# A change to a kernel

A Trainium2 kernel in raw Bass. Each change is traced through the code before it is run; then its result is given, and at the end why.

## The inputs

From the reference program:

~~~python
D_MODEL = 1024
BATCH = 1
SEQ = 512
DEPTH = 1
SSM_HEADS = 16
SSM_HEAD_DIM = 64
SSM_WIDTH = SSM_HEADS * SSM_HEAD_DIM
SSM_GROUPS = 2
SSM_STATE = 128
CONV_WIDTH = 4
CHUNK = 128
CONV_DIM = SSM_WIDTH + 2 * SSM_GROUPS * SSM_STATE
ATT_HEADS = 16
ATT_HEAD_DIM = 64
ATT_WIDTH = ATT_HEADS * ATT_HEAD_DIM
Q_BLOCK = 128
MIX_WIDTH = SSM_WIDTH + ATT_WIDTH
D_FF = 4 * D_MODEL
SPLITS = [SSM_WIDTH,
          SSM_WIDTH + CONV_DIM,
          SSM_WIDTH + CONV_DIM + SSM_HEADS,
          SSM_WIDTH + CONV_DIM + SSM_HEADS + ATT_WIDTH,
          SSM_WIDTH + CONV_DIM + SSM_HEADS + 2 * ATT_WIDTH,
          SSM_WIDTH + CONV_DIM + SSM_HEADS + 3 * ATT_WIDTH]
IN_COLS = SPLITS[-1] + ATT_HEADS
DEEPNORM_ALPHA = (2.0 * DEPTH) ** 0.25
DEEPNORM_BETA = (8.0 * DEPTH) ** -0.25
LN_EPS = 1e-5
RMS_EPS = 1e-5
CHUNK_2 = 64
N_PREV_CHUNKS = 8
BAND = N_PREV_CHUNKS + 1
D_MIX = D_MODEL
HEAD_DIM = 64
ATTN_WIDTH = D_MIX // 2
N_ATTN_HEADS = ATTN_WIDTH // HEAD_DIM
CONV_K = 3
def setup_inputs(seed=0):
    out = dict(first_inputs(seed))
    for name, value in second_inputs(seed + 1).items():
        if name != "x":
            out[name + "_2"] = value
    return out
def setup_inputs(seed=0):
    import zlib
    import numpy as np
    out = dict(_drawn_inputs(seed))
    spreads = {}
    factors = {'b_ada': 2.808,
     'conv_b': 8.0,
     'ssm_norm_w': 2.728,
     'ln1_b': 4.015,
     'ln2_b': 4.179,
     'q_norm_g_2': 8.0,
     'k_norm_g_2': 8.0,
     'rel_bias_2': 8.0}
    for name, (base, spread) in spreads.items():
        noise = np.random.default_rng([zlib.crc32(name.encode()), seed]).standard_normal(out[name].shape)
        drawn = base * np.exp(spread * noise) if base else spread * noise
        out[name] = __import__('jax').numpy.asarray(drawn.astype(out[name].dtype))
    for name, factor in factors.items():
        out[name] = (out[name] * factor).astype(out[name].dtype)
    return out
~~~

## The kernel

This version passes the check below. Parts that the changes do not touch are left out, as marked.

~~~python
from contextlib import ExitStack
import numpy as np
import concourse.bass as bass
from concourse import mybir
F32 = mybir.dt.float32
F32R = mybir.dt.float32r
ALU = mybir.AluOpType
ACT = mybir.ActivationFunctionType
AX = mybir.AxisListType.X
P = 128
S = 512
D = 1024
TB = S // P
KT = D // P
# ... lines 15 to 20 left out
C_Q = C_DT + SSM_H
C_K, C_V = C_Q + 1024, C_Q + 2048
# ... lines 23 to 34 left out
U_XBC = 1
U_Z = U_XBC + 6
U_QK = U_Z + 4
U_V = U_QK + 2
U_QK1 = U_V + 4
U_WO1 = U_QK1 + 6
U_WO2 = U_WO1 + 4
U_FF1 = U_WO2 + 4
U_QKV2 = U_FF1 + 8 * QUARTERS
U_CP = U_QKV2 + 6
U_WO3 = U_CP + 4
# ... lines 46 to 53 stand in the diff
N_FF1 = (6, 2)
N_QKV2 = (N_FF1[0] + 2 * QUARTERS, N_FF1[1] + 2 * QUARTERS)
N_WO3 = (N_QKV2[0] + 2, N_QKV2[1] + 1)
N_FF2 = (N_WO3[0] + 1, N_WO3[1] + 1)
T_H, T_SSM, T_ATT, T_X1 = 0, 8, 16, 24
# ... lines 59 to 72 left out
class Link:
    def __init__(self, eng, sem):
        self.eng, self.sem, self.n, self.extra = eng, sem, 0, 0
    def __call__(self, ins):
        self.n += 1
        ins.then_inc(self.sem, 1)
        self.eng.wait_ge(self.sem, self.extra + self.n)
    def enter(self, i, per):
        self.start, self.per, self.extra = self.n, per, i * per
# ... lines 82 to 84 left out
def build(nc, x, c, w_ada, b_ada, w_in, conv_w, conv_b, dt_bias, a_log, d_skip, ssm_norm_w, f_bias,
# ... lines 86 to 88 left out
    with ExitStack() as ctx:
        def sb(name, shape, dt=F32):
            return ctx.enter_context(nc.sbuf_tensor(name, shape, dt))
        def sem(name):
            return ctx.enter_context(nc.semaphore(name))
        bank = [ctx.enter_context(nc.psum_tensor(f"bank{b}", [P, 512], F32)) for b in range(8)]
        raw = sb("raw", [P, 2, 2048])
        w_hi = sb("w_hi", [P, 2, 2048], F32R)
        w_lo = sb("w_lo", [P, 2, 2048], F32R)
        a_hi = [sb(f"a_hi{n}", [P, KT, S], F32R) for n in range(2)]
        a_lo = [sb(f"a_lo{n}", [P, KT, S], F32R) for n in range(2)]
        tmp = sb("tmp", [P, 2, S])
# ... lines 101 to 110 left out
        ada = view(0, 4, KT, 512)
        z_y = view(0, TB, D)
# ... lines 113 to 117 left out
        xc = view(19456, 1024)
# ... lines 119 to 148 left out
        ones = sb("ones", [P, P])
        vec_in = view(16384, 2, P)
        vec = sb("vec", [P, 2, P])
        cact = sb("cact", [P, KT])
        mod = sb("mod", [P, 80])
# ... lines 154 to 168 left out
        v0, v1 = vec[:, 0, :], vec[:, 1, :]
        V_BADA, V_CONVW, V_CONVB, V_SSM = 0, 48, 96, 108
# ... lines 171 to 173 left out
        landed = [sem("landed0"), sem("landed1")]
        w_hi_made, w_lo_made, ticks = sem("w_hi_made"), sem("w_lo_made"), sem("ticks")
        evac = [sem("evac0"), sem("evac1")]
        turned = sem("turned")
        tile_made, a_hi_made, a_lo_made = sem("tile_made"), sem("a_hi_made"), sem("a_lo_made")
# ... lines 179 to 187 stand in the diff
        conv_act, xs_t, xs_made, cb_done, cb_evac = sem("conv_act"), sem("xs_t"), sem("xs_made"), sem("cb_done"), sem("cb_evac")
        bc_in = [sem("bc_in0"), sem("bc_in1")]
        bc_sub, bc_exp, score_made = sem("bc_sub"), sem("bc_exp"), sem("score_made")
        ex_in, ex_made, xc_made, xd_made = sem("ex_in"), sem("ex_made"), sem("xc_made"), sem("xd_made")
        y_mm, st_mm, prev_made, y_made = sem("y_mm"), sem("st_mm"), sem("prev_made"), sem("y_made")
        y_sq, rs_made, y_norm = sem("y_sq"), sem("rs_made"), sem("y_norm")
        ncb_in = [sem("ncb_in0"), sem("ncb_in1")]
        ncm_made, s_mm, s_made, mx_made, p_made = sem("ncm_made"), sem("s_mm"), sem("s_made"), sem("mx_made"), sem("p_made")
        pt_t, pt_made, o_mm, o_made = sem("pt_t"), sem("pt_made"), sem("o_mm"), sem("o_made")
        rows_in, g_mm, g_made, xre_in, acc0 = sem("rows_in"), sem("g_mm"), sem("g_made"), sem("xre_in"), sem("acc0")
        cp_read, rrow_mm, rrow_made, r2_made, xhat_made = sem("cp_read"), sem("rrow_mm"), sem("rrow_made"), sem("r2_made"), sem("xhat_made")
        ln_var, ln_rs, ln_made, sum_made = sem("ln_var"), sem("ln_rs"), sem("ln_made"), sem("sum_made")
        qk_sq, qk_rs, qk_made, q2_t, q2_made = sem("qk_sq"), sem("qk_rs"), sem("qk_made"), sem("q2_t"), sem("q2_made")
        ext_out, rel_in, rel_made, pool_in = sem("ext_out"), sem("rel_in"), sem("rel_made"), sem("pool_in")
        m_made, m_mm, out_sent = sem("m_made"), sem("m_mm"), sem("out_sent")
        w_in_v = w_in[0].rearrange("(k p) n -> p k n", p=P)
        w_ada_v = w_ada[0].rearrange("(k p) n -> p k n", p=P)
# ... lines 205 to 214 left out
        def at(i, per, const):
            return i * per + const
        def left(ap):
            return ap.rearrange("p (k n) -> p k n", k=KT)[:, :, 0:P]
        @block.sync
        def _(sp):
            def load(i, per, u0, src, k, split=True):
                if split and not (isinstance(i, int) and i * per + u0 < 2):
                    sp.wait_ge(w_lo_made, at(i, per, u0 - 1))
                sp.dma_start(raw[:, u0 % 2].rearrange("p (k n) -> p k n", k=k), src).then_inc(landed[u0 % 2], 16)
            def columns(i, per, u0, w, col, split=True):
                load(i, per, u0, w[:, :, bass.ds(col, 256)], 8, split)
            def rows(i, per, u0, w, k, col, split=True):
                load(i, per, u0, w[:, bass.ds(k, 4), bass.ds(col, 512)], 4, split)
# ... lines 229 to 248 stand in the diff
                                          (V_SSM, ssm_norm_w, KT, 0), (V_ATT, attn_norm_w, KT, 1), (V_N1, norm1_g_2, KT, 1),
                                          (V_N2, norm2_g_2, KT, 1), (V_PS, pool_scale_2, 2, 1),
                                          (V_LN[0], ln1_g, KT, 1), (V_LN[0] + KT, ln1_b, KT, 1),
                                          (V_LN[1], ln2_g, KT, 1), (V_LN[1] + KT, ln2_b, KT, 1)):
                    sp.dma_start(vec_in[at_:at_ + n, side, :], src.rearrange("a (k p) -> (a k) p", k=n)).then_inc(vecs_in, 16)
                sp.dma_start(vec_in[V_CONVW:V_CONVW + 48, 0, :], conv_w[0].rearrange("i (k p) -> (i k) p", p=P)).then_inc(vecs_in, 16)
                sp.dma_start(vec_in[V_CW2:V_CW2 + 6, 1, :], conv_w_2[0].rearrange("i (k p) -> (i k) p", p=P)).then_inc(vecs_in, 16)
                for at_, src in ((V_QG, q_norm_g_2), (V_KG, k_norm_g_2)):
                    for half in range(2):
                        sp.dma_start(vec_in[at_:at_ + 1, 1, half * HD:half * HD + HD], src).then_inc(vecs_in, 16)
                sp.dma_start(xtok, x_v).then_inc(x_in, 16)
                for n in range(3):
                    sp.dma_start(ada[:, n], w_ada_v[:, :, n * 512:n * 512 + 512]).then_inc(ada_in[n], 16)
                sp.wait_ge(cleared, 3)
                unit = raw[:, 0].rearrange("p (k n) -> p k n", k=8)
                sp.dma_start(unit[:, :, 0:16], w_in_v[:, :, C_DT:C_DT + 16]).then_inc(landed[0], 16)
                sp.dma_start(unit[:, :, 32:48], w_in_v[:, :, C_F:C_F + 16]).then_inc(landed[0], 16)
                for dst, src in ((col64[0:16, 0:1], dt_bias), (col64[32:48, 0:1], f_bias), (col64[0:16, 2:3], a_log)):
                    sp.dma_start(dst, src.rearrange("a h -> h a")).then_inc(small_in, 16)
                sp.dma_start(ada[:, 3], w_ada_v[:, :, 1536:2048]).then_inc(ada_in[3], 16)
                sp.dma_start(dsk[:, :], bass.AP(d_skip.tensor, 0, [[0, P], [1, SSM_H]])).then_inc(small_in, 16)
            def feed_forward(u0, w1, w2):
                with sp.Fori(0, QUARTERS) as i:
                    for b in range(4):
                        columns(i, 8, u0 + b, w1, at(i, D, 256 * b))
                    for b in range(4):
                        rows(i, 8, u0 + 4 + b, w2, at(i, 8, 4 * (b % 2)), 512 * (b // 2))
            prelude()
# ... lines 277 to 296 stand in the diff
            four_rows(U_WO1, w_out_v, 0, 0)
            four_rows(U_WO2, w_out_v, KT, 0)
            feed_forward(U_FF1, *ff_v[0])
            four_rows(U_QKV2, w_in2_v, 0, 0)
            for b in range(2):
                rows(0, 0, U_QKV2 + 4 + b, w_in2_v, 4 * b, 1024)
            for b in range(4):
                columns(0, 0, U_CP + b, w_in2_v, 1536 + 256 * b)
            for b in range(4):
                rows(0, 0, U_WO3 + b, w_out2_v, 4 * (1 - b % 2), 512 * (b // 2))
            feed_forward(U_FF2, *ff_v[1])
            sp.wait_ge(evac[0], 4 * (N_FF2[0] + 2 * QUARTERS))
            sp.dma_start(out_v[:, :, 0:512], x1[:, :, 0:512]).then_inc(out_sent, 16)
            for t in range(TB):
                sp.wait_ge(evac[1], 4 * (N_FF2[1] + 2 * QUARTERS - 1) + t + 1)
                sp.dma_start(out_v[:, t, 512:1024], x1[:, t, 512:1024]).then_inc(out_sent, 16)
            sp.wait_ge(out_sent, 16 * (TB + 1))
        @block.gpsimd
        def _(pool):
            link = Link(pool, pool_link)
            def constants():
                pool.memset(vec_in[:], 0.0).then_inc(cleared, 1)
                pool.memset(raw[:, 0], 0.0).then_inc(cleared, 1)
# ... lines 320 to 323 left out
                pool.memset(ones[:], 1.0).then_inc(consts, 1)
# ... lines 325 to 337 left out
            def inv_root(n, src, dst, scale, eps, signal, o=0):
                link(pool.tensor_scalar(st2[:, o:o + n], src, scale, eps, ALU.mult, ALU.add))
                pool.tensor_tensor(dst, st2[:, o:o + n], nhalf[:, 0:n], ALU.pow).then_inc(signal, 1)
# ... lines 341 to 347 left out
            def lo(u0, i=0, per=0):
                pool.wait_ge(w_hi_made, at(i, per, u0 + 1))
                pool.tensor_tensor(w_lo[:, u0 % 2], raw[:, u0 % 2], w_hi[:, u0 % 2].bitcast(F32), ALU.subtract)\
                    .then_inc(w_lo_made, 1)
# ... lines 352 to 457 left out
        def _(act):
            link = Link(act, act_link)
            def hi(u0, i=0, per=0, ada_per=0, late=False):
                act.wait_ge(landed[u0 % 2], at(i, ada_per * 8 + 8 * per, 16 * (u0 // 2 + 1 + (u0 % 2 == 0) + ada_before(u0))))
                if not (isinstance(i, int) and i * per + u0 < 2):
                    act.wait_ge(ticks, at(i, 2 * per, 2 * u0 - 2 + 2 * late))
                part = left if u0 == U_DTF else lambda ap: ap
                act.activation(part(w_hi[:, u0 % 2]), part(raw[:, u0 % 2]), ACT.Copy).then_inc(w_hi_made, 1)
# ... lines 466 to 474 left out
            def read_rows(u0, s, dst, scale=None):
                for t in range(TB):
                    act.wait_ge(ticks, 2 * u0 + 3 + t // 2)
                    act.activation(dst(t), bank[4 * s + t][:], ACT.Copy, scale=scale(t) if scale else 1.0).then_inc(evac[s], 1)
            def squares(turn, src, junk, after, n):
                for t in range(TB):
                    act.wait_ge(after, n(t))
                    act.activation(junk, src[:, t], ACT.Square, accum_out=st[:, t:t + 1]).then_inc(y_sq, 1)
                    act.wait_ge(y_sq, 4 * turn + t + 1)
# ... lines 484 to 497 left out
            def feed_forward(u0, m0, n0, i, last):
                for b in range(2):
                    for j in range(4):
# ... lines 501 to 503 left out
                        act.wait_ge(ticks, at(i, 16, 2 * (u0 + 2 * b) + j + 1))
                        act.wait_ge(tile_made, at(i, 8, m0 + k - 1))
                        act.activation(rl[:, k % 2], bank[4 * b + j][:], ACT.Relu).then_inc(evac[b], 1)
                        act.wait_ge(evac[b], at(i, 8, 4 * n0[b] + j + 1))
                        act.activation(a_hi[1][:, k], rl[:, k % 2], ACT.Square).then_inc(a_hi_made, 1)
# ... lines 509 to 511 left out
            def g_row(turn, b, place):
                for half in range(2):
                    act.wait_ge(g_mm, 2 * turn + half + 1)
                    act.activation(row[:, place, 512 * half:512 * half + 512], bank[b + half][:], ACT.Copy).then_inc(g_made, 1)
            act.wait_ge(vecs_made, 1)
            act.activation(cact[:], v1[:, V_C:V_C + KT], ACT.Silu).then_inc(c_made, 1)
            hi(U_DTF)
            act.wait_ge(mod_made, 1)
            for k in range(KT):
                turned_hi(R_H, 0, k, k, mod[:, 8 + k:9 + k], mod[:, k:k + 1])
            hi(U_XBC)
            act.wait_ge(small_in, 64)
            act.wait_ge(consts, 7)
            act.activation(col64[0:16, 3:4], col64[0:16, 2:3], ACT.Exp).then_inc(a_col, 1)
            act.wait_ge(dtf_abs, 1)
            act.activation(dtf[0:64, 2], dtf[0:64, 1], ACT.Exp, scale=-1.0).then_inc(dtf_exp, 1)
            hi(U_XBC + 1)
# ... lines 529 to 535 stand in the diff
            def read_z(n):
                act.wait_ge(ticks, 2 * U_Z + n + 1)
                act.activation(z_y[:, n % 4, 512 * (n // 4):512 * (n // 4) + 512], bank[6][:], ACT.Silu).then_inc(z_read, 1)
            def decays(ch):
                e, b = ex2[:, ch % 2], bc[:, ch % 2]
# ... lines 541 to 571 left out
            def qk_tile(g, j, u, b):
                act.wait_ge(ticks, 2 * u + j + 1)
                act.activation(qk[:, g % 2, j], bank[b][:], ACT.Copy, scale=HD ** -0.5 if j < 2 else 1.0).then_inc(qk_read, 1)
            hi(U_QK, late=True)
            hi(U_QK + 1)
            for j in range(2):
                qk_tile(0, j, U_QK, (6, 5)[j % 2])
            hi(U_V)
            for k in range(4):
                turned_hi(R_SSM, 1, k, k, v0[:, V_SSM + k:V_SSM + k + 1])
            qk_tile(0, 2, U_QK, 6)
            for k in range(4, 8):
# ... lines 584 to 590 stand in the diff
            hi(U_V + 4)
            read_rows(U_V + 2, 1, lambda t: vtok[:, t, 512:1024])
            def wo1_tile(n):
                act.wait_ge(ticks, 2 * U_WO1 + n + 1)
                if n == 0:
                    act.wait_ge(rs_made, 1)
                t, half = n % 4, n // 4
                act.activation(yacc[:, t, 512 * half:512 * half + 512], bank[n % 2][:], ACT.Copy,
                               scale=st[:, 4 + t:5 + t]).then_inc(yacc_read, 1)
# ... lines 600 to 644 left out
            act.activation(tmp[:, 1], bank[4][:], ACT.Copy).then_inc(rrow_made, 1)
# ... lines 646 to 674 left out
        def _(dve):
            link = Link(dve, dve_link)
            def tile_lo(t0, m0, buf, k, i=0, per=0):
                dve.wait_ge(a_hi_made, at(i, per, t0 + 1))
                dve.tensor_tensor(a_lo[buf][:, k], tmp[:, m0 % 2], a_hi[buf][:, k].bitcast(F32), ALU.subtract)\
                    .then_inc(a_lo_made, 1)
            def tmp_free(t0, i=0, per=0):
                if not (isinstance(i, int) and i * per + t0 < 2):
                    dve.wait_ge(a_lo_made, at(i, per, t0 - 1))
            def split_affine(t0, m0, buf, scale, bias):
                for k in range(KT):
                    dve.wait_ge(a_hi_made, t0 + k + 1)
                    tmp_free(t0 + k)
# ... lines 688 to 697 stand in the diff
                    dve.wait_ge(mx_made, h)
                for q in range(TB):
                    ins = dve.reduce_max(rinv[:, 0, q:q + 1], src(q), AX)
                    link(ins)
                if h >= 2:
# ... lines 703 to 719 left out
            def gain(turn):
                dve.wait_ge(turned, (R_X1, R_N2)[turn] + 8)
                dve.wait_ge(rows_in, 32 * turn + 32)
                for t in range(TB):
                    link(dve.tensor_tensor(x1[:, t], x1[:, t], row[:, 1], ALU.mult))
                    dve.tensor_tensor(x1[:, t], x1[:, t], row[:, 2], ALU.add).then_inc(ln_made, 1)
            def feed_forward(u0, t0, m0, n0, i, add):
                for b in range(2):
                    for j in range(4):
                        k = 4 * b + j
                        dve.wait_ge(evac[b], at(i, 8, 4 * n0[b] + j + 1))
                        tmp_free(t0 + k, i, 8)
                        dve.tensor_tensor(tmp[:, k % 2], rl[:, k % 2], rl[:, k % 2], ALU.mult).then_inc(tile_made, 1)
                        dve.wait_ge(tile_made, at(i, 8, m0 + k + 1))
                        tile_lo(t0 + k, m0 + k, 1, k, i, 8)
                for b in range(2):
                    for t in range(TB):
# ... lines 737 to 760 stand in the diff
                dve.wait_ge(consts, 7)
                dve.wait_ge(a_col, 1)
                link(dve.tensor_scalar(col64[0:16, 3:4], col64[0:16, 3:4], -1.0, None, ALU.mult))
                dve.wait_ge(ticks, 2)
                dve.tensor_scalar(W[0], bank[0][0:64, :], col64[:, 0:1], col64[:, 1:2], ALU.add, ALU.mult).then_inc(evac[0], 4)
                dve.wait_ge(evac[0], 4)
                dve.scalar_tensor_tensor(W[1], W[0], -1.0, W[0], ALU.mult, ALU.max).then_inc(dtf_abs, 1)
                dve.wait_ge(dtf_exp, 1)
                link(dve.tensor_scalar(W[3], W[2], 2.0, None, ALU.add))
# ... lines 770 to 773 left out
                for n in range(17, 1, -2):
                    link(dve.scalar_tensor_tensor(W[5], W[5], 1.0 / n, W[4], ALU.add, ALU.mult))
                link(dve.scalar_tensor_tensor(W[5], W[5], 1.0, W[3], ALU.add, ALU.mult))
                link(dve.tensor_scalar(W[0], W[0], 0.0, None, ALU.max))
                link(dve.scalar_tensor_tensor(W[0], W[5], 2.0, W[0], ALU.mult, ALU.add))
                link(dve.tensor_scalar(W[2], W[0], col64[:, 3:4], None, ALU.mult))
                for ch in range(TB):
                    part = slice(ch * P, ch * P + P)
                    dve.tensor_tensor_scan(dtf[0:16, 1, part], ones[0:16, :], dtf[0:16, 2, part], 0.0,
                                           ALU.mult, ALU.add).then_inc(scanned, 1)
                dve.tensor_tensor_scan(dtf[32:48, 1, :], ones[32:48, 0:1].broadcast_to([16, S]), dtf[32:48, 2, :], 0.0,
# ... lines 785 to 790 stand in the diff
                        return v0[:, bass.ds(at(i, 4, V_CONVW + n * CT + j), 1)]
                    link(dve.tensor_scalar(tile, bank[j][:], tap(3), v0[:, bass.ds(at(i, 4, V_CONVB + j), 1)],
                                           ALU.mult, ALU.add))
                    for lag in (1, 2, 3):
                        ins = dve.scalar_tensor_tensor(tile[:, lag:], bank[j][:, 0:S - lag], tap(3 - lag),
                                                       tile[:, lag:], ALU.mult, ALU.add)
                        if lag < 3:
                            link(ins)
                        else:
                            ins.then_inc(evac[0], 1)
# ... lines 801 to 804 left out
            def ssd():
# ... lines 806 to 825 left out
                def inputs(ch):
                    if ch:
                        dve.wait_ge(y_mm, ch)
                    dve.tensor_tensor(by_head(xc), by_head(xs[:, ch]), per_head(dta[:, ch, 0:16]), ALU.mult).then_inc(xc_made, 1)
                    dve.wait_ge(xc_made, ch + 1)
# ... lines 831 to 839 stand in the diff
                    b4 = bc[:, ch % 2].rearrange("p (g e) l -> p g e l", g=2)
                    c4 = cbm[:, ch].rearrange("p (g l) -> p g l", g=2).unsqueeze(2).broadcast_to([P, 2, 8, P])
                    dve.tensor_tensor(b4, b4, c4, ALU.mult).then_inc(score_made, 1)
                    if ch < TB - 1:
                        decay_in(ch + 1)
                    dve.wait_ge(y_mm, ch + 1)
                    for g in range(2):
                        part = slice(512 * g, 512 * g + 512)
                        if ch:
                            d = e[:, 0, 8 * g:8 * g + 8].unsqueeze(2).broadcast_to([P, 8, HD])
                            link(dve.tensor_tensor(by_head(off[:, part]), by_head(bank[2 + g][:]), d, ALU.mult))
                            link(dve.tensor_tensor(yc[:, part], off[:, part], yc[:, part], ALU.add))
                        dve.tensor_tensor(yc[:, part], bank[g][:], yc[:, part], ALU.add).then_inc(y_made, 1)
                    if ch < TB - 1:
                        if ch:
                            link(dve.tensor_tensor(by_head(prev), by_head(prev), per_head(e[:, 1]), ALU.mult))
                        for g in range(2):
                            part = slice(512 * g, 512 * g + 512)
                            if ch:
                                dve.tensor_tensor(prev[:, part], bank[4 + g][:], prev[:, part], ALU.add).then_inc(prev_made, 1)
                            else:
# ... lines 861 to 866 stand in the diff
                    dve.tensor_tensor(z_y[:, t], xs[:, t], z_y[:, t], ALU.mult).then_inc(yz_made, 1)
            def fox_scores(h):
                dve.wait_ge(ncm_made, h + 1)
                if h >= 2:
                    dve.wait_ge(pt_t, 3 * (h - 1))
                dve.wait_ge(s_mm, h + 1)
                for q in range(TB):
# ... lines 874 to 877 left out
                    ins = dve.tensor_tensor(dst[:, q * P:q * P + P], bank[b][:, o + q * P:o + q * P + P],
# ... lines 879 to 881 left out
                    else:
                        ins.then_inc(s_made, 1)
# ... lines 884 to 904 left out
            def pooling(n):
                if n == 0:
                    pool_counts()
                for n in (n,):
                    u, m = cp[:, 6 + n], cp[:, 2 + n]
                    src, at_ = u, 0
                    for lag in (1, 2) if n == 0 else (1, 2, 4, 8):
# ... lines 912 to 914 left out
                        src, at_ = dst, 1 - at_
                    for po, place, w in ((0, at_, 2 if n == 0 else 8), (64, 1 - at_, 4 if n == 0 else 16)):
# ... lines 917 to 919 left out
                        ins = dve.scalar_tensor_tensor(m[h, 16:], cp[h, place, 16:], 1.0 / w, u[h, 16:], ALU.mult, ALU.subtract)
                        if po:
                            ins.then_inc(m_made, 1)
# ... lines 923 to 925 left out
            def split_pool():
                for n in range(2):
                    dve.wait_ge(m_mm, n + 1)
                    tmp_free(T_MIX + 2 + n)
                    dve.tensor_scalar(tmp[:, n], bank[CP_BANKS[n]][:], v1[:, V_PS + n:V_PS + n + 1], None, ALU.mult).then_inc(tile_made, 1)
                for n in range(2):
                    tile_lo(T_MIX + 2 + n, M_MIX + 2 + n, 1, 6 + n)
            def head_norm():
                dve.wait_ge(evac[0], 4 * (N_QKV2[0] + 1))
                dve.wait_ge(evac[1], 4 * (N_QKV2[1] + 1))
# ... lines 936 to 940 left out
                dve.wait_ge(qk_rs, 1)
                for n in range(2):
                    q = qkv2[:, n].rearrange("p t (h d) -> p (t h) d", d=HD)
                    dve.tensor_tensor(q, q, head_rs[:, 32 * n:32 * n + 32].unsqueeze(2).broadcast_to([P, 32, HD]), ALU.mult)\
# ... lines 945 to 958 stand in the diff
                if s < 16:
                    fox_scores(s)
            split_turned(T_ATT, 1, lambda k: v1[:, V_ATT + k:V_ATT + k + 1], ATT_BANKS)
            dve.wait_ge(xre_in, 16)
            dve.wait_ge(g_made, 2)
            dve.wait_ge(yacc_read, 8)
            for t in range(TB):
                link(dve.tensor_tensor(yacc[:, t], yacc[:, t], row[:, 0], ALU.mult))
                link(dve.scalar_tensor_tensor(yacc[:, t], xre[:, t], ALPHA, yacc[:, t], ALU.mult, ALU.add))
            dve.wait_ge(rs_made, 2)
            dve.wait_ge(g_made, 2)
            for half in range(2):
                for t in range(TB):
                    part = slice(512 * half, 512 * half + 512)
                    dve.wait_ge(ticks, 2 * (U_WO2 + 2 * half) + 3 + t // 2)
                    dve.scalar_tensor_tensor(x1[:, t, part], bank[4 * half + t][:], st[:, 4 + t:5 + t], row[:, 0, part],
                                             ALU.mult, ALU.mult).then_inc(evac[half], 1)
                    dve.wait_ge(evac[half], 4 * N_WO2[half] + t + 1)
                    dve.tensor_tensor(x1[:, t, part], x1[:, t, part], yacc[:, t, part], ALU.add).then_inc(sum_made, 1)
                    dve.wait_ge(sum_made, 4 * half + t + 1)
# ... lines 979 to 985 left out
            def accumulate(b, t, part):
                dve.tensor_tensor(yacc[:, t, part], bank[4 * b + t][:], yacc[:, t, part], ALU.add).then_inc(evac[b], 1)
            def accumulate_last(b, t, part):
                accumulate(b, t, part)
                dve.wait_ge(evac[b], 4 * (N_FF1[b] + 2 * QUARTERS - 1) + t + 1)
                link(dve.tensor_tensor(yacc[:, t, part], yacc[:, t, part], row[:, 3, part], ALU.mult))
                dve.scalar_tensor_tensor(x1[:, t, part], x1[:, t, part], ALPHA, yacc[:, t, part], ALU.mult, ALU.add).then_inc(sum_made, 1)
# ... lines 993 to 1005 left out
            def read_cp(n):
                dve.wait_ge(rrow_made, 1)
                dve.wait_ge(ticks, 2 * U_CP + n + 1)
                dve.tensor_tensor(cp[:, n], bank[CP_BANKS[n % 2]][:], tmp[:, 1], ALU.mult).then_inc(cp_read, 1)
# ... lines 1010 to 1049 left out
        def _(pe):
# ... lines 1051 to 1054 left out
            def column_tile(u0, n, act_buf, dst, t0=None, i=0, per=0):
                s = u0 % 2
                if n == 0:
                    pe.wait_ge(w_lo_made, at(i, per, u0 + 1))
                for k in range(KT):
                    if t0 is not None:
                        pe.wait_ge(a_lo_made, t0 + k + 1)
# ... lines 1062 to 1065 left out
            def column_pair(u0, s, n_use, act_buf, t0=None, i=0, per=0, uses=0):
                pe.wait_ge(evac[s], at(i, 4 * uses, 4 * n_use))
                for j in range(4):
                    column_tile(u0 + j // 2, j % 2, act_buf, bank[4 * s + j][:], t0 if j == 0 else None, i, per)
            def row_half(u0, b, s, act_buf, kk0, first, final, wait=None, i=0, per=0):
                slot = (u0 + b) % 2
                pe.wait_ge(w_lo_made, at(i, per, u0 + b + 1))
                order = [(k, t) for k in range(4) for t in range(TB)] if b == 0 else [(k, t) for t in range(TB) for k in range(4)]
                for m, (k, t) in enumerate(order):
                    kk = kk0 + k
                    if wait and t == 0:
                        pe.wait_ge(a_lo_made, wait(kk))
# ... lines 1078 to 1083 left out
            def row_pair(u0, s, n_use, act_buf, t0=None, i=0, per=0, uses=0, tstep=0):
                pe.wait_ge(evac[s], at(i, 4 * uses, 4 * n_use))
                for b in range(2):
                    wait = None if t0 is None else lambda kk: at(i, tstep, t0 + kk + 1)
                    row_half(u0, b, s, act_buf, 4 * b, b == 0, b == 1, wait, i, per)
            def turn_blocks(src, banks, ready, set_free):
                for half in range(2):
                    if half:
                        set_free()
                    for t in range(TB):
                        if half == 0:
                            ready(t)
                        for k in range(4 * half, 4 * half + 4):
                            last = pe.transpose(bank[banks[k]][:, P * t:P * t + P], src[:, t, P * k:P * k + P], ident[:])
                            if t == TB - 1:
                                last.then_inc(turned, 1)
            def row_tile(u, n, act_buf, dst):
                for kk in range(KT):
                    slot, a, w = (u + kk // 4) % 2, slice(P * (n % 4), P * (n % 4) + P), slice(512 * (kk % 4), 512 * (kk % 4) + 512)
                    if kk % 4 == 0 and n % 4 == 0:
                        pe.wait_ge(w_lo_made, u + kk // 4 + 1)
# ... lines 1105 to 1120 stand in the diff
                        last = pe.transpose(bank[banks[k]][:, P * t:P * t + P], src[:, t, P * k:P * k + P], ident[:])
                    last.then_inc(turned, 1)
            def evacuated(n0, n1):
                pe.wait_ge(evac[0], 4 * n0)
                pe.wait_ge(evac[1], 4 * n1)
            def probs_t(h, src):
# ... lines 1127 to 1144 left out
            def g_row(col, b):
                for half in range(2):
                    for k in range(4):
                        m = col + 4 * half + k
                        last = pe.matmul(bank[b + half][:, k * P:k * P + P], mod[:, m:m + 1].broadcast_to([P, P]), ident[:],
                                         start=True, stop=True)
                    last.then_inc(g_mm, 1)
            pe.wait_ge(consts, 7)
            pe.wait_ge(vecs_in, 16 * 18)
            for n in range(2):
                last = pe.transpose(bank[7][:, P * n:P * n + P], vec_in[:, n, :], ident[:])
# ... lines 1156 to 1166 stand in the diff
            pe.wait_ge(a_lo_made, T_H + 6)
            for k in range(KT):
                pe.wait_ge(a_lo_made, T_H + k + 1)
                w = slice(256 * k, 256 * k + P)
                last = three(bank[0][:], w_hi[:, 0, w], w_lo[:, 0, w], a_hi[0][:, k], a_lo[0][:, k], k == 0, k == KT - 1)
                if k in (3, 7):
                    last.then_inc(ticks, 1)
            with pe.Fori(0, 3) as i:
# ... lines 1175 to 1186 stand in the diff
                last = pe.transpose(bank[2][:, 64 * b:64 * b + 64], dtf[0:64, b // 4, P * (b % 4):P * (b % 4) + P], ident[0:64, 0:64])
            last.then_inc(dta_t, 1)
            def z_tile(n):
                if n:
                    pe.wait_ge(z_read, n)
                else:
                    pe.wait_ge(a_lo_made, T_H + 8)
                row_tile(U_Z + 2 * (n // 4), n, 0, bank[6][:])
            z_tile(0)
            pe.wait_ge(conv_act, CT)
            for b in range(10):
                if b >= 4:
                    pe.wait_ge(xs_made, b - 3)
                for k in range(4):
                    if b < 8:
                        src = xbc[:, 4 * (b % 2) + k, P * (b // 2):P * (b // 2) + P]
                    else:
                        t, g = 2 * (b - 8) + k // 2, k % 2
                        src = xbc[:, 8 + g, P * t:P * t + P]
# ... lines 1206 to 1218 left out
            for ch in range(TB):
# ... lines 1220 to 1231 left out
                                  start=True, stop=True)
                pe.wait_ge(xc_made, ch + 1)
                pe.wait_ge(score_made, ch + 1)
                for h in range(SSM_H):
                    last = pe.matmul(bank[h // 8][:, HD * (h % 8):HD * (h % 8) + HD], bc[:, ch % 2, h, :],
# ... lines 1237 to 1250 stand in the diff
                    pe.wait_ge(yz_made, 4)
                    if j == 3:
                        pe.wait_ge(a_lo_made, T_SSM + 4)
# ... lines 1254 to 1263 stand in the diff
                    pe.wait_ge(yacc_read, n - 13)
                elif n >= 2:
# ... lines 1266 to 1275 stand in the diff
                if s < 16:
                    pe.wait_ge(qk_read, 4 * (s // 4 + 1))
                    if s:
                        pe.wait_ge(s_made, s)
# ... lines 1280 to 1298 left out
            pe.wait_ge(a_lo_made, T_ATT + 6)
            row_pair(U_WO2, 0, N_WO2[0], 1, T_ATT)
            pe.wait_ge(a_lo_made, T_ATT + 8)
# ... lines 1302 to 1304 left out
            def norm_ready(turn, n0):
                def ready(t):
                    if t == 0:
                        pe.wait_ge(evac[0], 4 * n0[0])
                    pe.wait_ge(xhat_made, 4 * turn + t + 1)
                return ready
            turn_blocks(x1, range(KT), norm_ready(0, N_FF1), lambda: pe.wait_ge(evac[1], 4 * N_FF1[1]))
# ... lines 1312 to 1318 left out
            turn_blocks(x1, range(KT), norm_ready(1, N_QKV2), lambda: pe.wait_ge(evac[1], 4 * N_QKV2[1]))
            pe.wait_ge(a_lo_made, T_N2 + 4)
# ... lines 1321 to 1323 left out
            pe.wait_ge(evac[1], 4 * N_WO3[1])
# ... lines 1325 to 1327 left out
            pe.wait_ge(evac[0], 4 * N_WO3[0])
# ... lines 1329 to 1410 left out
~~~

## The check

Each version is built for the chip and then run in the instruction-level simulator with its race detector on. The run must end, and the outputs must be finite and agree with the reference within bounds. A version can fail by a data race, a semaphore race, a deadlock, NaN or inf, wrong values, a read of memory that it has not written, or a refusal by the build. The simulator fills memory that was never written with NaN and refuses most reads of bytes that still belong to an earlier tile.

## Change 1, to the kernel above

~~~diff
--- before.py
+++ after.py
@@ -46,8 +46,9 @@
 U_FF2 = U_WO3 + 4
 UNITS = U_FF2 + 8 * QUARTERS
 N_ADA, ADA_EARLY = 24, 8
+N_LATE = N_ADA - ADA_EARLY
 def ada_before(u):
-    return 0 if u < U_XBC + 2 else 2 * ((u - U_XBC) // 2) if u < U_Z + 2 else 7 if u < U_QK else 8
+    return min(max(u - U_XBC, 0) // 2, N_LATE // 2)
 N_XBC = (1, 0)
 N_V = (4, 0)
 N_WO2 = (5, 1)
@@ -179,9 +180,10 @@
         dve_link, act_link, pool_link = sem("dve_link"), sem("act_link"), sem("pool_link")
         cleared, consts = sem("cleared"), sem("consts")
         vecs_in, vecs_t, vecs_made, c_made = sem("vecs_in"), sem("vecs_t"), sem("vecs_made"), sem("c_made")
-        x_in, small_in, mod_made, ada_used = sem("x_in"), sem("small_in"), sem("mod_made"), sem("ada_used")
+        x_in, small_in, mod_made = sem("x_in"), sem("small_in"), sem("mod_made")
         ada_in = [sem(f"ada_in{n}") for n in range(4)]
-        late_used, late_made = sem("late_used"), sem("late_made")
+        late_sum, col_mm, late_made = sem("late_sum"), sem("col_mm"), sem("late_made")
+        ada_sum = sem("ada_sum")
         z_read, qk_read, yacc_read, yz_made = sem("z_read"), sem("qk_read"), sem("yacc_read"), sem("yz_made")
         dtf_abs, dtf_exp, a_col, scanned = sem("dtf_abs"), sem("dtf_exp"), sem("a_col"), sem("scanned")
         acs_out, cum_out, dta_t, dta_made = sem("acs_out"), sem("cum_out"), sem("dta_t"), sem("dta_made")
@@ -229,20 +231,11 @@
             def four_rows(u0, w, k0, col0):
                 for b in range(4):
                     rows(0, 0, u0 + b, w, k0 + 4 * (b % 2), col0 + 512 * (b // 2))
-            def ada_late(i, per, n):
-                sp.dma_start(raw[:, (n + 1) % 2].rearrange("p (k n) -> p k n", k=8),
-                             w_ada_v[:, :, bass.ds(at(i, 256 * per, 256 * (ADA_EARLY + n)), 256)]).then_inc(landed[(n + 1) % 2], 16)
-            def ada_four(i):
-                for m in range(4):
-                    if m < 2:
-                        sp.wait_ge(w_lo_made, at(i, 2, U_XBC + m + 1))
-                    else:
-                        sp.wait_ge(late_used, at(i, 4, m - 1))
-                    ada_late(i, 4, m)
-            def ada_two(n, u):
-                for m in range(2):
-                    sp.wait_ge(w_lo_made, u + m + 1)
-                    ada_late(0, 0, n + m)
+            def ada_two(i, per, n):
+                for m in range(n, n + 2):
+                    sp.wait_ge(w_lo_made, at(i, per, U_XBC + m + 1))
+                    sp.dma_start(raw[:, (m + 1) % 2].rearrange("p (k n) -> p k n", k=8),
+                                 w_ada_v[:, :, bass.ds(at(i, 256 * per, 256 * (ADA_EARLY + m)), 256)]).then_inc(landed[(m + 1) % 2], 16)
             def prelude():
                 sp.wait_ge(cleared, 1)
                 for at_, src, n, side in ((V_C, c, KT, 1), (V_BADA, b_ada, 48, 0), (V_CONVB, conv_b, CT, 0),
@@ -277,20 +270,26 @@
             for b in range(2):
                 columns(0, 0, U_XBC + b, w_in_v, C_XBC + 256 * b)
             with sp.Fori(0, 2) as i:
-                ada_four(i)
+                ada_two(i, 2, 0)
                 for b in range(2):
-                    sp.wait_ge(late_used, at(i, 4, 3 + b))
+                    sp.wait_ge(late_sum, at(i, 2, 1 + b))
                     columns(i, 2, U_XBC + 2 + b, w_in_v, at(i, 512, C_XBC + 256 * (2 + b)), False)
-            ada_four(2)
+            ada_two(0, 0, 4)
             for half in range(2):
                 for b in range(2):
-                    sp.wait_ge(late_used, 11 + b + 2 * half)
+                    sp.wait_ge(late_sum, 5 + b + 2 * half)
                     rows(0, 0, U_Z + 2 * half + b, w_in_v, 4 * b, C_Z + 512 * half, False)
-                ada_two(12 + 2 * half, U_Z + 2 * half)
+                ada_two(0, 0, 6 + 2 * half)
             for b, col in enumerate((C_Q, C_K)):
-                sp.wait_ge(late_used, 15 + b)
+                sp.wait_ge(late_sum, 9 + b)
                 columns(0, 0, U_QK + b, w_in_v, col, False)
-            four_rows(U_V, w_in_v, 0, C_V)
+            ada_two(0, 0, 10)
+            for half in range(2):
+                for b in range(2):
+                    sp.wait_ge(late_sum, 11 + b + 2 * half)
+                    rows(0, 0, U_V + 2 * half + b, w_in_v, 4 * b, C_V + 512 * half, False)
+                ada_two(0, 0, 12 + 2 * half)
+            sp.wait_ge(late_sum, N_LATE)
             with sp.Fori(0, 3) as i:
                 columns(i, 2, U_QK1, w_in_v, at(i, 256, C_Q + 256))
                 columns(i, 2, U_QK1 + 1, w_in_v, at(i, 256, C_K + 256))
@@ -529,7 +528,7 @@
             def conv_silu(i, last):
                 for j in range(4):
                     if j % 2 == 0 and not last:
-                        hi(U_XBC + j // 2 + 2, i, 2, 4)
+                        hi(U_XBC + j // 2 + 2, i, 2, 2)
                     act.wait_ge(evac[0], at(i, 4, 4 * N_XBC[0] + j + 1))
                     tile = xbc[:, bass.ds(at(i, 4, j), 1), :].rearrange("p a b -> p (a b)")
                     act.activation(tile, tile, ACT.Silu).then_inc(conv_act, 1)
@@ -584,7 +583,7 @@
                 turned_hi(R_SSM, 1, k, k - 4, v0[:, V_SSM + k:V_SSM + k + 1])
             qk_tile(0, 3, U_QK, 5)
             hi(U_V + 1)
-            squares(0, z_y, tmp[:].rearrange("p a b -> p (a b)"), yz_made, lambda t: t + 1)
+            squares(0, z_y, xc, yz_made, lambda t: t + 1)
             hi(U_V + 2)
             read_rows(U_V, 0, lambda t: vtok[:, t, 0:512])
             hi(U_V + 3)
@@ -688,10 +687,10 @@
                     dve.tensor_scalar(tmp[:, k % 2], bank[k][:], scale(k), bias(k), ALU.mult, ALU.add).then_inc(tile_made, 1)
                     dve.wait_ge(tile_made, m0 + k + 1)
                     tile_lo(t0 + k, m0 + k, buf, k)
-            def split_turned(t0, buf, scale, banks):
+            def split_turned(t0, buf, scale, banks, k0=0):
                 for k in range(len(banks)):
                     dve.wait_ge(a_hi_made, t0 + k + 1)
-                    dve.scalar_tensor_tensor(a_lo[buf][:, k], bank[banks[k]][:], scale(k), a_hi[buf][:, k].bitcast(F32),
+                    dve.scalar_tensor_tensor(a_lo[buf][:, k0 + k], bank[banks[k]][:], scale(k), a_hi[buf][:, k0 + k].bitcast(F32),
                                              ALU.mult, ALU.subtract).then_inc(a_lo_made, 1)
             def maxima(h, src):
                 if h:
@@ -737,24 +736,48 @@
                         dve.wait_ge(ticks, at(i, 16, 2 * (u0 + 4 + 2 * b) + 3 + t // 2))
                         dve.wait_ge(evac[b], at(i, 8, 4 * (n0[b] + 1) + t))
                         add(b, t, slice(512 * b, 512 * b + 512))
+            def weigh(acc, src, before, signal):
+                for wait in before:
+                    dve.wait_ge(*wait)
+                link(dve.tensor_scalar(acc, src(0), cact[:, 0:1], None, ALU.mult))
+                for k in range(1, KT):
+                    ins = dve.scalar_tensor_tensor(acc, src(k), cact[:, k:k + 1], acc, ALU.mult, ALU.add)
+                    if k < KT - 1:
+                        link(ins)
+                    else:
+                        ins.then_inc(signal, 1)
+            def late_ada(n, i=0):
+                slot = (n + 1) % 2
+                before = [(landed[slot], at(i, 32, 16 * (n // 2 * 2 + 2 + 2 * (slot == 0)))),
+                          (col_mm, at(i, 2, 4 + n - 1))]
+                weigh(tmp[:, 1, 256 * (n % 2):256 * (n % 2) + 256], lambda k: raw[:, slot, 256 * k:256 * k + 256],
+                      before, late_sum)
             def start():
                 dve.wait_ge(vecs_t, 1)
                 dve.tensor_copy(vec[:].rearrange("p a b -> p (a b)"), bank[7][:, 0:256]).then_inc(vecs_made, 1)
                 dve.wait_ge(vecs_made, 1)
-                dve.wait_ge(ada_used, ADA_EARLY)
+                dve.wait_ge(c_made, 1)
+                for n in range(4):
+                    before = [(ada_in[n], 16)] + ([(col_mm, n - 1)] if n >= 2 else [])
+                    weigh(tmp[:, n % 2], lambda k: ada[:, n, k], before, ada_sum)
+                dve.wait_ge(col_mm, 4)
                 link(dve.tensor_tensor(mod[:, 0:16], bank[7][:, 256:272], v0[:, V_BADA:V_BADA + 16], ALU.add))
                 dve.tensor_scalar(mod[:, 8:16], mod[:, 8:16], 1.0, None, ALU.add).then_inc(mod_made, 1)
                 split_affine(T_H, M_H, 0, lambda k: mod[:, 8 + k:9 + k], lambda k: mod[:, k:k + 1])
             def late_mod():
-                dve.wait_ge(late_used, N_ADA - ADA_EARLY)
-                link(dve.tensor_tensor(mod[:, 16:48], bank[7][:, 0:32], v0[:, V_BADA + 16:V_BADA + 48], ALU.add))
+                dve.wait_ge(col_mm, 4 + 12)
+                link(dve.tensor_tensor(mod[:, 16:40], bank[7][:, 0:24], v0[:, V_BADA + 16:V_BADA + 40], ALU.add))
                 link(dve.tensor_scalar(mod[:, 16:24], mod[:, 16:24], 1.0, None, ALU.add))
-                link(dve.tensor_scalar(mod[:, 32:48], mod[:, 32:48], 1.0, None, ALU.add))
+                link(dve.tensor_scalar(mod[:, 32:40], mod[:, 32:40], 1.0, None, ALU.add))
                 for n, factor in ((48, mod[:, 32:40]), (64, v1[:, V_N1:V_N1 + KT])):
                     for m in range(2):
                         v = V_LN[(n - 48) // 16] + KT * m
                         link(dve.tensor_tensor(mod[:, n + KT * m:n + KT * m + KT], v1[:, v:v + KT], factor, ALU.mult))
                 dve.tensor_tensor(mod[:, 56:64], mod[:, 56:64], mod[:, 24:32], ALU.add).then_inc(late_made, 1)
+            def last_mod():
+                dve.wait_ge(col_mm, 4 + N_LATE)
+                link(dve.tensor_tensor(mod[:, 40:48], bank[3][:, 0:8], v0[:, V_BADA + 40:V_BADA + 48], ALU.add))
+                dve.tensor_scalar(mod[:, 40:48], mod[:, 40:48], 1.0, None, ALU.add).then_inc(late_made, 1)
             def softplus():
                 W = [dtf[0:64, n] for n in range(6)]
                 dve.wait_ge(small_in, 64)
@@ -785,6 +808,8 @@
                                        ALU.mult, ALU.add).then_inc(scanned, 1)
             def convolve(i):
                 for j in range(4):
+                    if j < 2:
+                        late_ada(j, i)
                     dve.wait_ge(ticks, at(i, 4, 2 * U_XBC + j + 1))
                     tile = xbc[:, bass.ds(at(i, 4, j), 1), :].rearrange("p a b -> p (a b)")
                     def tap(n):
@@ -831,9 +856,11 @@
                     dve.tensor_tensor(by_head(xd), by_head(xc), per_head(ex2[:, ch % 2, 2]), ALU.mult).then_inc(xd_made, 1)
                     link(dve.tensor_tensor(by_head(xs[:, ch]), by_head(xs[:, ch]), per_head(dsk[:]), ALU.mult))
                 decay_in(0)
+                late_ada(6)
                 dve.wait_ge(xs_made, 10)
                 dve.wait_ge(cum_out, 16)
                 inputs(0)
+                late_ada(7)
                 for ch in range(TB):
                     e, yc = ex2[:, ch % 2], xs[:, ch]
                     dve.wait_ge(bc_exp, ch + 1)
@@ -861,6 +888,8 @@
                                 dve.tensor_copy(prev[:, part], bank[4 + g][:]).then_inc(prev_made, 1)
                         dve.wait_ge(prev_made, 2 * ch + 2)
                         inputs(ch + 1)
+                    if ch >= 2:
+                        late_ada(6 + ch)
                 dve.wait_ge(y_made, 2 * TB)
                 for t in range(TB):
                     dve.wait_ge(z_read, 5 + t)
@@ -945,14 +974,21 @@
                         .then_inc(qk_made, 1)
             start()
             softplus()
+            dve.wait_ge(a_lo_made, T_H + 8)
             with dve.Fori(0, 3) as i:
-                link.enter(i, 12)
+                link.enter(i, 12 + 14)
                 convolve(i)
             link.leave(3)
             ssd()
+            for half in range(2):
+                late_ada(10 + half)
+                split_turned(T_SSM + 4 * half, 1, lambda k: v0[:, V_SSM + k + 4 * half:V_SSM + k + 4 * half + 1], range(4), 4 * half)
             late_mod()
-            split_turned(T_SSM, 1, lambda k: v0[:, V_SSM + k:V_SSM + k + 1], (0, 1, 2, 3, 0, 1, 2, 3))
+            for n in range(12, N_LATE):
+                late_ada(n)
             for s in range(18):
+                if s == 1:
+                    last_mod()
                 if s >= 2:
                     h = s - 2
                     output(h, att[:, :, h * HD:h * HD + HD])
@@ -1105,16 +1141,13 @@
                     last = three(dst, a_hi[act_buf][:, kk, a], a_lo[act_buf][:, kk, a],
                                  w_hi[:, slot, w], w_lo[:, slot, w], kk == 0, kk == KT - 1)
                 last.then_inc(ticks, 1)
-            def ada_unit(src, col, signal):
-                for h in range(2):
-                    for k in range(KT):
-                        last = pe.matmul(bank[7][:, bass.ds(col + h, 1)], src(k, h), cact[:, k:k + 1],
-                                         start=k == 0, stop=k == KT - 1)
+            def sum_columns(src, b, col, n, signal):
+                for h in range(n):
+                    last = pe.matmul(bank[b][:, bass.ds(col + h, 1)], src[:, P * h:P * h + P], ones[:, 0:1], start=True, stop=True)
                 last.then_inc(signal, 1)
-            def ada_late(n, count, i=0, per=0):
-                slot = (n + 1) % 2
-                pe.wait_ge(landed[slot], at(i, 48, 16 * count))
-                ada_unit(lambda k, h: raw[:, slot, 256 * k + P * h:256 * k + P * h + P], at(i, 2 * per, 2 * n), late_used)
+            def late_columns(n, i=0, b=7, col=0):
+                pe.wait_ge(late_sum, at(i, 2, n + 1))
+                sum_columns(tmp[:, 1, 256 * (n % 2):256 * (n % 2) + 256], b, at(i, 4, 2 * n - col), 2, col_mm)
             def turn(src, n=KT, first=0, banks=range(KT)):
                 for k in range(first, first + n):
                     for t in range(TB):
@@ -1156,11 +1189,9 @@
             last.then_inc(vecs_t, 1)
             pe.wait_ge(x_in, 16)
             turn(xtok, KT - 1)
-            pe.wait_ge(c_made, 1)
-            for n in range(ADA_EARLY):
-                pe.wait_ge(ada_in[n // 2], 16)
-                o = 256 * (n % 2)
-                ada_unit(lambda k, h: ada[:, n // 2, k, o + P * h:o + P * h + P], 256 + 2 * n, ada_used)
+            for n in range(4):
+                pe.wait_ge(ada_sum, n + 1)
+                sum_columns(tmp[:, n % 2], 7, 256 + 4 * n, 4, col_mm)
             pe.wait_ge(mod_made, 1)
             turn(xtok, 1, KT - 1)
             pe.wait_ge(w_lo_made, 1)
@@ -1175,12 +1206,8 @@
                 for j in range(4):
                     pe.wait_ge(evac[0], at(i, 4, 4 * N_XBC[0]))
                     column_tile(U_XBC + j // 2, j % 2, 0, bank[j][:], None, i, 2)
-                    if j == 0:
-                        ada_late(0, 2, i, 4)
-                        ada_late(1, 4, i, 4)
-                    elif j == 1:
-                        ada_late(2, 3, i, 4)
-                        ada_late(3, 5, i, 4)
+                    if j % 2 == 1:
+                        late_columns(j // 2, i)
             pe.wait_ge(scanned, 5)
             pe.wait_ge(evac[0], 4 * (N_XBC[0] + 3))
             for b in range(8):
@@ -1237,14 +1264,14 @@
                                      xc[:, HD * h:HD * h + HD], start=True, stop=True)
                 last.then_inc(y_mm, 1)
                 if ch == 0:
-                    ada_late(12, 11)
-                    ada_late(13, 13)
-                elif ch == 3:
-                    ada_late(14, 13)
-                    ada_late(15, 15)
+                    late_columns(6)
+                    late_columns(7)
                 for n in Z_TILES[ch]:
                     z_tile(n)
+            late_columns(8)
             for j in range(4):
+                if j == 1:
+                    late_columns(9)
                 pe.wait_ge(z_read, 8)
                 if j >= 2:
                     pe.wait_ge(qk_read, j - 1)
@@ -1254,10 +1281,15 @@
                     turn(z_y, 4, 4 * (j - 2), (0, 1, 2, 3) * 2)
                 column_tile(U_QK + j // 2, j % 2, 0, bank[(6, 5)[j % 2]][:])
             pe.wait_ge(a_lo_made, T_SSM + 8)
+            late_columns(10)
+            late_columns(11)
             row_pair(U_V, 0, N_V[0], 0)
             pe.wait_ge(qk_read, 4)
             pe.wait_ge(late_made, 1)
             row_pair(U_V + 2, 1, N_V[1], 0)
+            pe.wait_ge(evac[0], 4 * (N_V[0] + 1))
+            late_columns(12, b=3, col=24)
+            late_columns(13, b=3, col=24)
             evacuated(N_V[0] + 1, N_V[1] + 1)
             def filler_free(n):
                 if n >= 14:
@@ -1266,10 +1298,14 @@
                     pe.wait_ge(qk_read, 4 + n - 1)
             for s in range(18):
                 if s >= 2:
+                    if s == 2:
+                        pe.wait_ge(late_made, 2)
                     probs_t(s - 2, prob[:, s % 2])
                 if s < 12:
                     filler_free(s)
                     column_tile(U_QK1 + s // 2, s % 2, 0, bank[s % 2][:])
+                if s < 2:
+                    late_columns(14 + s, b=3, col=24)
                 if s >= 2:
                     h = s - 2
                     values(h, probT, lambda k: vtok[:, k, h * HD:h * HD + HD])
~~~

### Trace

1. The hunks, in order.
- `ada_before`: new count of late ada loads per slot; `N_LATE` = 16.
- Semaphores: `ada_used` and `late_used` go; `late_sum`, `col_mm`, `ada_sum` come.
- SP: `ada_two` loads late chunk m into `raw[:, (m+1)%2]`, one pair after each pair of units, up to m = 15.
- ACT: `hi` takes `ada_per` 2; the junk of `squares(0)` moves from `tmp` to `xc`.
- DVE: `split_turned` gains `k0`; `weigh` and `late_ada` fold chunks over k into `tmp`; `late_mod` is split, with `last_mod` reading `bank[3]`; call sites in `convolve`, `ssd` and main.
- PE: `sum_columns` and `late_columns` sum partitions against `ones[:, 0:1]` into `bank[7]` or `bank[3]`.

2. `landed` counts. Slot 0 gets DTF in two DMAs (32); unit 1 brings slot 1 to 16, unit 2 brings slot 0 to 48. Chunk 0 brings slot 1 to 32, chunk 1 brings slot 0 to 64. `late_ada(0)`: 16·(0+2+0) = 32; `late_ada(1)`: 16·(0+2+2) = 64. Each pair adds 32, matching `at(i, 32, …)`; n = 15 gives 16·18 = 288 = 64+7·32. `hi(3)`: 16·(1+1+0+1) = 48, the third load on slot 1. Per trip 2·8+8·2 = 32. With U_Z = 7, U_QK = 11, U_V = 13: `hi(17)` gives 16·(8+1+8) = 272; slot 1 has units 1,3,…,17 (9) and 8 chunks, 17 loads. The counts agree.

3. Reuse of `raw`. Chunk m waits `w_lo_made >= U_XBC+m+1`, so unit 1+m, of the same slot, has been read. Unit 3+m waits `late_sum >= m+1`: loop 1+b+2i, Z 5..8, QK 9,10, V 11..14, and `late_sum >= 16` before unit 17. Each load follows the last reader of its slot.

4. Early `weigh`. n = 2 waits `col_mm >= 1` before rewriting `tmp[:, 0]`, n = 3 waits 2; PE waits `ada_sum >= n+1`. `split_affine` follows `col_mm >= 4`. `ones` is covered by `pe.wait_ge(consts, 7)`. Columns 256+4n+h keep the old order. DVE's read of `bank[7][:, 0:256]` ends at `vecs_made`, ahead of `ada_sum`.

5. Link counts. Two `weigh` calls give 2·7 = 14 links, plus 4·3 = 12: `12 + 14` is right. `dve.wait_ge(a_lo_made, T_H + 8)` frees `tmp[:, 1]` before the loop.

6. `col_mm` in the loop. `late_ada(n)` waits 3+n, so column set n−2, the last reader of the same half of `tmp[:, 1]`, is done. Trip 0: PE runs tiles 0, 1, `late_columns(0)`, tiles 2, 3, `late_columns(1)`. DVE runs `late_ada(0)`, conv j=0, `late_ada(1)`, which waits 4 and needs chunk 1, hence only `lo` of unit 2 through `hi(U_XBC + 1)`. Trip 1: n = 2 waits 5, n = 3 waits 6, both given in trip 0. `hi(3)` needs `late_sum >= 1` and `ticks >= 4`. `hi(4)` sits behind Silu j = 0, 1, which need only ticks 3, 4 and chunk 1. Trips 1 and 2 repeat this without a cycle.

7. SSD. `late_ada(6)` waits `col_mm >= 9`, `late_ada(7)` waits 10, both from the loop; they need `lo` of units 7 and 8. Unit 7 waits `late_sum >= 5`, unit 8 waits 6. The place of `hi(U_Z)` on ACT is left out, but `z_tile(0)` needs both units and precedes the transposes behind `xs_made >= 10`, so they come in time. `late_ada(8)` after ch 2 waits 11, given after PE's ch 0, and needs unit 9 split. `late_ada(9)` after ch 3 waits 12 and needs unit 10 split. Units 9 and 10 wait `late_sum` 7 and 8, both before ch 0. `Z_TILES` and the places of `hi(9)`, `hi(10)` are left out. The old PE code took the chunk after unit 9 behind its ch 3; DVE now takes it before ch 3, so `hi(9)` must not stand behind `y_made` of ch 3. That cannot be settled from the printed lines.

8. QK phase. PE: `late_columns(8)` needs `late_sum >= 9` (after ch 2). j = 0 needs unit 11, loaded after `late_sum >= 9`, and `hi(U_QK, late=True)` with `ticks >= 22`, the eighth z tile. `late_columns(9)` needs 10. DVE: `late_ada(10)` waits `col_mm >= 13` and unit 11 split; then `split_turned` half 0 needs `a_hi_made` 9..12, from ACT after `hi(U_V)`. Unit 13 waits `late_sum >= 11` and, in SP order, the issue of chunk 11 (`w_lo_made >= 13`, unit 12). `hi(13)` waits `ticks >= 24`, j = 0, 1. All are reachable. `late_ada(11)` waits 14 and gives `late_sum` 12 before half 1. With `k0` = 4 and `t0` = T_SSM+4 the waits are 13..16 and the banks 0..3, as before.

9. V phase. `late_mod` waits `col_mm >= 16`, given after `a_lo_made >= 16`. Does `late_ada(12)` stall `row_pair`? It waits `col_mm >= 15` and unit 13 split; n = 13 waits 16 and unit 14. Unit 15 needs `late_sum >= 13`, unit 16 needs 14. n = 14 waits 17, n = 15 waits 18, from `late_columns(12)` and `(13)` after both row pairs, which need nothing later than `late_sum` 14 and `late_made` 1. Unit 17 waits `late_sum >= 16` and is first used by PE at s = 0, after those columns. The chain closes.

10. `bank[7]`. `late_columns(10)`, `(11)` write columns 20..23. DVE reads 0:24, and `pe.wait_ge(late_made, 1)` holds `row_pair(U_V + 2, 1, …)`, which overwrites banks 4..7. Each column is a single start/stop matmul; the Trainium skill, "PSUM — Partial Sum Buffer", says `first_mm` clears bits and not data, so earlier columns survive.

11. `bank[3]`. Columns 2n−24: 0..7 for n = 12..15. The first write follows `evac[0] >= 20`, ACT's read of bank 3 in `read_rows(U_V, 0, …)`. `last_mod` waits `col_mm >= 20`, given at s = 1; on DVE it follows `fox_scores(0)`. What else touches bank 3 at s = 0 and 1? `pe.wait_ge(late_made, 2)` guards `probs_t` at s = 2, which points to bank 3 being a transpose bank first rewritten there. The banks of the score matmuls and of `probs_t` are left out. At s = 1 the scores wait `s_made >= 1`, which precedes `last_mod`; `col_mm` 20 needs only `late_sum` 16.

12. `tmp` against other users. `squares(0)` no longer writes `tmp`, which removes the clash with `late_ada(12..15)`. Its new target `xc` is last read by PE's ch 3 matmuls and by DVE's `xd` op in `inputs(3)`. ACT waits `yz_made >= 1`, which follows `y_made >= 8`, hence `y_mm >= 4`. The `xd` op of ch 3 carries `xd_made`; the next linked op and later waits come after it on the in-order DVE queue, so the read is behind a completed later instruction. Shape: `xc` is 1024 wide, like `z_y[:, t]`. The body of `turned_hi` and the later users of `view(19456, …)` are left out.

13. Values. The sum over k on DVE and over partitions on PE equals the old contraction, in fp32 throughout. `mod[:, 40:48]` gets bias and +1 as before; its reader `g_row` comes on PE after `late_made >= 2`. Other waits on `late_made >= 1` still see columns 16..39 and 48..79. Operands are legal: at most one PSUM input per DVE op, SBUF inputs start at partition 0.

14. Weighing. No printed line shows a fault: counts, slot reuse and link totals agree. The open risks are a cycle through ACT's unseen `hi(9)`/`hi(10)` placement (deadlock), then an unseen user of `bank[3]` or `xc` (race). The riskiest new access is the `bank[3]` parking of columns 0..7, closed before by `pe.wait_ge(evac[0], 4 * (N_V[0] + 1))` and after by `pe.wait_ge(late_made, 2)`. The forecast is a pass.

Verdict before the run: it passes the check (chance of passing: 62 in 100).

### Result

The version passed the check.

## Why change 1 passed

A near version deadlocked:

~~~text
DeadlockException: Deadlock detected!
simulate(): machine quiescent with 51 timeline(s) still parked — deadlock:
  core 0 I-156: parked on SemWait { wait: SyncWait { sync_type: semaphore, id: 127, ant_name: Some("late_sum"), wait_mode: sem_ge_imm, wait_value: Some(11), wait_reg: None }, receive_overhead_ns: 0 }
  core 0 I-2724: parked on SemWait { wait: SyncWait { sync_type: semaphore, id: 109, ant_name: Some("a_hi_made"), wait_mode: sem_ge_imm, wait_value: Some(9), wait_reg: None }, receive_overhead_ns: 7 }
[cut]
~~~

From that version to this one:

~~~diff
--- before.py
+++ after.py
@@ -982,6 +982,6 @@
             ssd()
             for half in range(2):
+                late_ada(10 + half)
                 split_turned(T_SSM + 4 * half, 1, lambda k: v0[:, V_SSM + k + 4 * half:V_SSM + k + 4 * half + 1], range(4), 4 * half)
-                late_ada(10 + half)
             late_mod()
             for n in range(12, N_LATE):
~~~

The tightest place is the order on DVE in `for half in range(2): late_ada(10 + half); split_turned(...)`. `split_turned` for half 0 waits `a_hi_made >= T_SSM + 1 = 9`. ACT gives that in `turned_hi(R_SSM, 1, k, k, …)`, which stands behind `hi(U_V)` in its queue. `hi(U_V)` needs unit 13 in `raw[:, 1]`, and SP issues that load only after `sp.wait_ge(late_sum, 11 + b + 2 * half)`, which is 11 for b = 0, half = 0. The eleventh increment of `late_sum` comes from `late_ada(10)`.

The passing version runs `late_ada(10)` first. It needs only `col_mm >= 13` and chunk 10, which loads once unit 11 is split (`w_lo_made >= 12`). The near version has the two calls swapped, which closes a cycle: DVE waits on ACT, ACT on SP, SP on DVE. The message names two of its waits: I-156 on `late_sum >= 11` and I-2724 on `a_hi_made >= 9`, likely SP's unit 13 load and DVE's first `split_turned` wait.

The rule comes from the code and the message: a wait holds its engine's stream, so an increment that the wait depends on, even through other engines, must be issued ahead of it. The pass covers the simulator only; the chip is not run.

The trace in hindsight. The forecast was right. Step 8 decided it: it put `late_ada(10)` before `split_turned` half 0 and traced `a_hi_made` 9..12 through `hi(U_V)` to `late_sum >= 11`, the chain that hung the near version. Step 12 named the wrong range for the clash that moving the junk of `squares(0)` off `tmp` removes. `late_ada(14)` and `late_ada(15)` need units 15 and 16 split, and `hi(U_V + 2)` stands behind `squares(0)` on ACT, so they were already ordered after it. The unordered accesses to `tmp[:, 1]` were the reads of `late_columns(10)` and `(11)` and the writes of `late_ada(12)` and `(13)`.

Steps 7 and 11 rested on left-out lines: the places of `hi(U_Z)`, `hi(9)`, `hi(10)`, `Z_TILES` and the banks of `probs_t`. Step 11 guessed bank 3's role from `late_made >= 2`. Step 13 placed the `g_row` call that reads `mod[:, 40:48]` after `late_made >= 2`, but that call is not printed. Step 12 closed the `xd` read of `xc` on DVE queue order, not on a printed wait on `xd_made`. The pass settles, for the simulator, the doubted cycle at `hi(9)`/`hi(10)` and the doubted races on `bank[3]` and `xc`.

To carry over. When a new consumer of a shared DMA slot is placed on an engine that also waits on results downstream of that slot's next load, follow each of its later waits back through the other engines. The increment that frees the slot must be issued before the first such wait.
